# A change to a kernel

A Trainium2 kernel in raw Bass. Each change is traced through the code before it is run; then its result is given, and at the end why.

## The inputs

From the reference program:

~~~python
D_MODEL = 1024
BATCH = 1
SEQ = 512
DEPTH = 1
N_HEADS_A = D_MODEL // 128
HEAD_DIM_A = 64
A_QK_WIDTH = N_HEADS_A * 2 * HEAD_DIM_A
A_V_WIDTH = N_HEADS_A * 2 * HEAD_DIM_A
N_HEADS_B = D_MODEL // 128
DK_B = 128
DV_B = 128
B_QK_WIDTH = N_HEADS_B * DK_B
B_V_WIDTH = N_HEADS_B * DV_B
CONV_B = 4
CHUNK_B = 64
N_BRANCH = 2
D_FF = ((8 * D_MODEL // 3 + 127) // 128) * 128
CONV_FF = 3
D_PLE = 256
N_BUCKETS = 32
MAX_DISTANCE = 128
Q_BLOCK = 128
EPS = 1e-6
NEG_INF = -1e30
SPLITS = (A_QK_WIDTH, A_QK_WIDTH, A_V_WIDTH, B_QK_WIDTH, B_QK_WIDTH, B_V_WIDTH, B_V_WIDTH, N_HEADS_B, N_HEADS_B, N_BRANCH * D_MODEL)
D_IN = sum(SPLITS)
kernel_name = "hybrid_diffattn_gdn_convffn_block"
_drawn_inputs = setup_inputs
def setup_inputs(seed: int = 0) -> dict:
    key = jax.random.key(seed)
    ks = jax.random.split(key, 26)
    f32 = jnp.float32
    nrm = lambda k, shape, s: jax.random.normal(k, shape, f32) * s
    gain = lambda k, shape: 1.0 + 0.02 * jax.random.normal(k, shape, f32)
    dt = jnp.exp(jax.random.uniform(ks[10], (DEPTH, N_HEADS_B), f32, math.log(1e-3), math.log(1e-1)))
    return {
        "x": nrm(ks[0], (BATCH, SEQ, D_MODEL), 1.0),
        "p": nrm(ks[1], (DEPTH, BATCH, SEQ, D_PLE), 1.0),
        "w_in": nrm(ks[2], (DEPTH, D_MODEL, D_IN), D_MODEL ** -0.5),
        "attn_norm": gain(ks[3], (DEPTH, D_MODEL)),
        "qnorm_a": gain(ks[4], (DEPTH, HEAD_DIM_A)),
        "knorm_a": gain(ks[5], (DEPTH, HEAD_DIM_A)),
        "lam_a": nrm(ks[6], (DEPTH, 4, HEAD_DIM_A), 0.1),
        "subln_a": gain(ks[7], (DEPTH, 2 * HEAD_DIM_A)),
        "rel_bias": nrm(ks[8], (N_BUCKETS, N_HEADS_A), 0.3),
        "conv_b": nrm(ks[9], (DEPTH, CONV_B, 2 * B_QK_WIDTH + B_V_WIDTH), CONV_B ** -0.5),
        "a_log_b": jnp.log(jax.random.uniform(ks[11], (DEPTH, N_HEADS_B), f32, 1.0, 16.0)),
        "dt_bias_b": dt + jnp.log(-jnp.expm1(-dt)),
        "onorm_b": gain(ks[12], (DEPTH, DV_B)),
        "w_br_a": nrm(ks[13], (DEPTH, A_V_WIDTH, D_MODEL), A_V_WIDTH ** -0.5),
        "w_br_b": nrm(ks[14], (DEPTH, B_V_WIDTH, D_MODEL), B_V_WIDTH ** -0.5),
        "w_out": nrm(ks[15], (DEPTH, D_MODEL, D_MODEL), D_MODEL ** -0.5),
        "ffn_norm": gain(ks[16], (DEPTH, D_MODEL)),
        "w_up": nrm(ks[17], (DEPTH, D_MODEL, 2 * D_FF), D_MODEL ** -0.5),
        "conv_ff": nrm(ks[18], (DEPTH, CONV_FF, 2 * D_FF), CONV_FF ** -0.5),
        "conv_ff_bias": nrm(ks[19], (DEPTH, 2 * D_FF), 0.01),
        "w_down": nrm(ks[20], (DEPTH, D_FF, D_MODEL), D_FF ** -0.5),
        "ple_norm": gain(ks[21], (DEPTH, D_MODEL)),
        "w_ple_gate": nrm(ks[22], (DEPTH, D_MODEL, D_MODEL), D_MODEL ** -0.5),
        "w_ple_proj": nrm(ks[23], (DEPTH, D_PLE, D_MODEL), D_PLE ** -0.5),
    }
def setup_inputs(seed=0):
    import zlib
    import numpy as np
    out = dict(_drawn_inputs(seed))
    spreads = {}
    factors = {'attn_norm': 3.555,
     'qnorm_a': 7.974,
     'knorm_a': 6.906,
     'subln_a': 52.531,
     'onorm_b': 42.52,
     'ffn_norm': 12.279,
     'conv_ff_bias': 24.311,
     'ple_norm': 200.0,
     'rel_bias': 4.738,
     'p': 8.0,
     'w_ple_gate': 8.0,
     'w_ple_proj': 8.0}
    for name, (base, spread) in spreads.items():
        noise = np.random.default_rng([zlib.crc32(name.encode()), seed]).standard_normal(out[name].shape)
        drawn = base * np.exp(spread * noise) if base else spread * noise
        out[name] = __import__('jax').numpy.asarray(drawn.astype(out[name].dtype))
    for name, factor in factors.items():
        out[name] = (out[name] * factor).astype(out[name].dtype)
    return out
~~~

## The kernel

This version passes the check below. Parts that the changes do not touch are left out, as marked.

~~~python
import math
from contextlib import ExitStack
import numpy as np
import concourse.bass as bass
from concourse import mybir
F32 = mybir.dt.float32
F32R = mybir.dt.float32r
ALU = mybir.AluOpType
ACT = mybir.ActivationFunctionType
AX_X = mybir.AxisListType.X
P = 128
T = 512
NT = T // P
D = 1024
KD = D // P
H = 8
HEAD = 64
LEVELS = (1, 2, 4, 8, 16, 32, 64)
# ... lines 19 to 25 stand in the diff
PLE = 256
KP = PLE // P
PIECE = 2
# ... lines 29 to 35 stand in the diff
CONST_COLS = C_HOT * P + 384
LINE = 384
PA_ATTN, PA_FFN, PA_PLE, PA_CONV, PA_QN, PA_KN, PA_SUB, PA_ON = 0, 8, 16, 24, 120, 121, 122, 123
PA_TAP = (128, 128 + 44, 256)
PA_FBIAS = 256 + 44
def constants():
    c = np.zeros((P, CONST_COLS), np.float32)
    j, i = np.meshgrid(np.arange(P), np.arange(P), indexing="ij")
    def put(n, a):
        c[:, n * P:(n + 1) * P] = a
    put(C_ID, j == i)
    put(C_FLIP, j + i == P - 1)
    put(C_CUM, j <= i)
    put(C_HALF, j // HEAD == i // HEAD)
    put(C_ONES, np.ones((P, P)))
    put(C_MASK, np.where(j <= i, 0.0, NEG))
    j, i = np.arange(P)[:, None] % HEAD, np.arange(HEAD)[None, :]
    for n, m in enumerate(LEVELS[:-1]):
        c[:, C_SMALL + n * HEAD:C_SMALL + (n + 1) * HEAD] = (
            (j // (2 * m) == i // (2 * m)) & (j // m % 2 == 0) & (i // m % 2 == 1))
    c[:, C_SMALL + (NL - 1) * HEAD:C_SMALL + NL * HEAD] = j == i
# ... lines 57 to 65 left out
class Chunk:
    def __init__(self, number, slot, arrival, bank, uses):
        self.number = number
        self.slot = slot
        self.arrival = arrival
        self.bank = bank
        self.uses = uses
class Segment:
    def __init__(self, stream, turns, slots, banks):
        self.first, self.turns, self.slots, self.banks = stream.count, turns, slots, banks
        self.slot0, self.bank0 = dict(stream.slot), dict(stream.bank)
        stream.count += turns * len(slots)
        for s in slots:
            stream.slot[s] = stream.slot.get(s, 0) + turns
        for b in banks:
            stream.bank[b] = stream.bank.get(b, 0) + turns
    def at(self, n, turn=0):
        turn, n = turn + n // len(self.slots), n % len(self.slots)
        s, b = self.slots[n], self.banks[n]
        return Chunk(turn * len(self.slots) + (self.first + n), s,
                     turn * self.slots.count(s) + (self.slot0.get(s, 0) + self.slots[:n].count(s) + 1),
# ... lines 87 to 96 stand in the diff
        self.ba = Segment(self, 1, [0], [0])
        def heads(n):
            k = self.count - 4
            return Segment(self, 1, [(self.count + i) % 4 for i in range(n)], [HEAD_BANKS[(k + i) % 3] for i in range(n)])
        self.first = Segment(self, 1, [1, 2, 3], [1, 0, 2])
# ... lines 102 to 108 stand in the diff
        self.out = Segment(self, KD // 4, slots, four)
        self.up = [None] * 3
        self.down = [None] * 3
        for name, n in FFN_ORDER:
            if name == "up":
                self.up[n] = Segment(self, FFN_PARTS[n] // 2, slots, four)
            else:
                self.down[n] = Segment(self, KD // 4, slots, four)
        self.ple = Segment(self, KD // 2, slots, four)
FFN_PARTS = (8, 8, 6)
FFN_FIRST = (0, 8, 16)
FFN_ORDER = (("up", 0), ("up", 1), ("down", 0), ("up", 2), ("down", 1), ("down", 2))
FFN_HALF = (0, 1, 0)
def build(nc, x, p, w_in, attn_norm, qnorm_a, knorm_a, lam_a, subln_a, rel_bias, conv_b, a_log_b,
          dt_bias_b, onorm_b, w_br_a, w_br_b, w_out, ffn_norm, w_up, conv_ff, conv_ff_bias, w_down,
          ple_norm, w_ple_gate, w_ple_proj, consts, out):
    stream = Stream()
    ctx = ExitStack()
    with ctx:
        def sb(name, shape, dt=F32, stack=ctx):
            return stack.enter_context(nc.sbuf_tensor(name, shape, dt))
        sems = {}
        def sem(name):
# ... lines 132 to 137 left out
        hn_hi = sb("hn_hi", [P, KD, T], F32R)
        hn_lo = sb("hn_lo", [P, KD, T], F32R)
# ... lines 140 to 163 left out
        qa_raw, ka_raw, va_raw, qa, ka, va = (
            sb(n, [P, T], F32, ws) for n in ("qa_raw", "ka_raw", "va_raw", "qa", "ka", "va"))
# ... lines 166 to 170 left out
        x_tok = sb("x_tok", [P, NT, D], F32, first)
# ... lines 172 to 180 left out
        junk = sb("junk", [P, D], F32, first)
# ... lines 182 to 184 left out
        qb, kb0, kb1, vb, zb = (sb(n, [P, T], F32, ws) for n in ("qb", "kb0", "kb1", "vb", "zb"))
        kb = (kb0, kb1)
# ... lines 187 to 206 left out
        x_back = sb("x_back", [P, NT, D], F32, ws)
# ... lines 208 to 211 left out
        late = ExitStack()
        fa_hi = sb("fa_hi", [P, 16, T], F32R, late)
        fa_lo = sb("fa_lo", [P, 16, T], F32R, late)
        sqn = [sb(f"sqn{n}", [P, T], F32, late) for n in range(2)]
        rs = sb("rs", [P, T], F32, late)
        late.close()
        late = ExitStack()
        y_tok = sb("y_tok", [P, NT, D], F32, late)
        yg = sb("yg", [P, T], F32, late)
        yT = [sb(f"yT{n}", [P, T], F32, late) for n in range(2)]
        late.close()
# ... lines 223 to 233 left out
        w_in0, w_up0, w_down0, gate0, proj0 = w_in[0], w_up[0], w_down[0], w_ple_gate[0], w_ple_proj[0]
# ... lines 235 to 253 left out
        def _(sp):
            def load(c, w, col0, k=KD, row0=0):
                if not isinstance(c.number, int):
                    split = sp.to_reg(c.number - 3)
                    sp.wait_ge(sem("consts_in"), 16)
                    sp.wait_ge(low_ready, split)
                elif c.number > 3:
                    sp.wait_ge(low_ready, c.number - 3)
                src = w[row0:row0 + k * P, bass.ds(col0, P)].rearrange("(k p) n -> p k n", p=P)
                sp.dma_start(raw[c.slot][:, 0:k, :], src).then_inc(arrived[c.slot], 16)
# ... lines 264 to 267 left out
            load(stream.ba.at(0), w_in0, COLS["ba"])
            sp.dma_start(hot[:, :], consts[0:33, C_HOT * P:]).then_inc(sem("lines_in"), 16)
            sp.dma_start(tab[0:32, :], rel_bias).then_inc(sem("lines_in"), 16)
            load(stream.first.at(0), w_in0, COLS["qa"])
# ... lines 272 to 274 left out
            for n, name in enumerate(("ka", "va")):
                load(stream.first.at(1 + n), w_in0, COLS[name])
            sp.wait_ge(sem("line_ready"), 1)
            sp.dma_start(dram_line, line[:, :]).then_inc(sem("line_out"), 16)
            sp.wait_ge(sem("line_out"), 16)
            skew = bass.AP(tensor=dram_line.tensor, offset=0, ap=[[1, P], [LINE, H], [1, 256]])
            sp.dma_start(slope[:, :, :], skew).then_inc(sem("slope_in"), 16)
            for n, name in enumerate(LEAD):
                load(stream.lead.at(n), w_in0, COLS[name] + (AHEAD[name] - 1) * P)
            def rows_of(h):
                if h > 0:
                    sp.wait_ge(sem("rows_read"), h)
                    sp.wait_ge(sem("eg"), h)
                src = bass.AP(tensor=dram_rows.tensor, offset=h * P, ap=[[0, P], [H * P, NT], [1, P]])
                sp.dma_start(crow[:, :, :], src).then_inc(sem("rows_in"), 16)
            sp.wait_ge(sem("cum_turned"), 1)
            sp.dma_start(dram_rows, cum_rows[:, :]).then_inc(sem("cum_out"), 16)
            sp.wait_ge(sem("cum_out"), 16)
            rows_of(0)
            for h in range(H - 2):
                for n, name in enumerate(TURN):
                    if n == 3:
                        rows_of(h + 1)
                    load(stream.heads[h].at(n), w_in0, h * P + (COLS[name] + AHEAD[name] * P))
            for n, name in enumerate(LATE):
# ... lines 300 to 306 stand in the diff
                        load(seg.at(q, n), w_in0, n * (2 * P) + (gate + q * P))
                    for q in range(2):
                        load(seg.at(2 + q, n), branch, n * (2 * P) + q * P)
            sp.wait_ge(sem("ob_done"), H + 1)
            for t in range(NT):
                sp.dma_start(x_back[:, t, :], x[0, t * P:(t + 1) * P, :]).then_inc(sem("x_back_in"), 16)
            with sp.Fori(0, KD // 4) as n:
                for q in range(4):
                    load(stream.out.at(q, n), wout0, n * (4 * P) + q * P)
            for name, part in FFN_ORDER:
                if name == "up":
                    with sp.Fori(0, FFN_PARTS[part] // 2) as n:
                        for q in range(4):
                            first = (FFN_FIRST[part] + q // 2) * P + (q % 2) * FF
                            load(stream.up[part].at(q, n), w_up0, n * (2 * P) + first)
                    if part == 0:
                        sp.wait_ge(product_ready, stream.up[0].first)
                        sp.dma_start(p_tok[:, :, :], p[0, 0].rearrange("(t q) c -> q t c", q=P)).then_inc(sem("p_in"), 16)
                else:
                    with sp.Fori(0, KD // 4) as n:
                        for q in range(4):
                            load(stream.down[part].at(q, n), w_down0, n * (4 * P) + q * P,
                                 FFN_PARTS[part], FFN_FIRST[part] * P)
            with sp.Fori(0, KD // 2) as n:
                for q in range(4):
                    c = stream.ple.at(q, n)
                    if q % 2 == 0:
                        load(c, gate0, n * (2 * P) + (q // 2) * P)
                    else:
                        load(c, proj0, n * (2 * P) + (q // 2) * P, KP)
# ... lines 337 to 342 left out
        def _(pool):
            def split(c, k=KD):
                pool.wait_ge(high_ready, c.number + 1)
                for k0 in range(0, k, PIECE):
                    ks = slice(k0, min(k0 + PIECE, k))
                    ins = pool.tensor_tensor(wlo[c.slot][:, ks, :], raw[c.slot][:, ks, :],
                                             whi[c.slot][:, ks, :].bitcast(F32), ALU.subtract)
                ins.then_inc(low_ready, 1)
            def both(c):
                if isinstance(c.number, int):
                    come, multiplied = c.arrival * 16, c.number - 3
                else:
                    come, multiplied = pool.to_reg(c.arrival * 16), pool.to_reg(c.number - 3)
                    pool.wait_ge(sem("consts_in"), 16)
                pool.wait_ge(arrived[c.slot], come)
                if not isinstance(multiplied, int) or multiplied > 0:
                    pool.wait_ge(product_ready, multiplied)
                pool.tensor_copy(whi[c.slot][:, :, :], raw[c.slot][:, :, :]).then_inc(high_ready, 1)
                split(c)
            for c in [stream.ba.at(0)] + [stream.first.at(n) for n in range(3)] + [stream.lead.at(n) for n in range(6)]:
                both(c)
# ... lines 364 to 372 stand in the diff
            for n in range(12, 16):
                split(stream.mix_a.at(n))
            segments = [(stream.mix_b, [KD] * 4), (stream.out, [KD] * 4)]
            for name, part in FFN_ORDER:
                if name == "up":
                    segments.append((stream.up[part], [KD] * 4))
                else:
                    segments.append((stream.down[part], [FFN_PARTS[part]] * 4))
            segments.append((stream.ple, [KD, KP] * 2))
            for seg, ks in segments:
                with pool.Fori(0, seg.turns) as n:
                    for q in range(4):
                        split(seg.at(q, n), ks[q])
        @block.tensor
        def _(pe):
            for name in ("a_turned", "a_scores"):
                pe.sem_inc(sem(name), 1)
            def gemm(c, x_hi, x_lo, k=KD, x0=0, more=None, ready=None):
                pe.wait_ge(low_ready, c.number + 1)
                if not isinstance(c.uses, int) or c.uses > 0:
                    pe.wait_ge(bank_free[c.bank], c.uses)
                acc = bank[c.bank][:, :]
                for i in range(k):
                    if ready is not None:
                        pe.wait_ge(sem(ready[0]), ready[1] + i + 1)
                    for n, (w, xx) in enumerate(((whi, x_hi), (whi, x_lo), (wlo, x_hi))):
                        last = i == k - 1 and n == 2
                        mm = pe.matmul(acc, w[c.slot][:, i, :], xx[:, x0 + i, :],
                                       start=(i == 0 and n == 0), stop=last)
                    if i < k - 1:
                        yield
                if more is not None:
                    mm = more(acc)
                mm.then_inc(product_ready, 1)
                yield
# ... lines 408 to 445 left out
            run(gemm(stream.ba.at(0), hn_hi, hn_lo, ready=("h_split", 0)))
# ... lines 447 to 453 left out
            run(gemm(stream.first.at(0), hn_hi, hn_lo))
# ... lines 455 to 458 left out
            run(gemm(stream.first.at(1), hn_hi, hn_lo))
# ... lines 460 to 463 left out
            run(gemm(stream.first.at(2), hn_hi, hn_lo))
# ... lines 465 to 478 left out
            def scores(h, i):
# ... lines 480 to 484 left out
                for j in range(2):
                    s = slice(64 * j, 64 * j + 64)
                    mm = pe.matmul(bank[3 + j][:, 0:(i + 1) * P], qa[s, i * P:(i + 1) * P],
                                   ka[s, 0:(i + 1) * P], start=True, stop=True)
# ... lines 489 to 494 left out
            def attend(h):
                pe.wait_ge(sem("a_wT"), h * 4 + 4)
                pe.wait_ge(sem("va_ready"), h + 1)
                for t in range(NT):
                    mm = pe.matmul(bank[3][:, t * P:T], va[:, t * P:(t + 1) * P], wT[:, t, t * P:T],
                                   start=(t == 0), stop=(t == NT - 1), skip_group_check=True)
                mm.then_inc(sem("a_out"), 1)
            def k_turn(h):
# ... lines 503 to 505 left out
                for t in range(NT):
                    mm = pe.transpose(tiles(6)[:, t, :], kb[h % 2][:, t * P:(t + 1) * P], ident)
# ... lines 508 to 511 left out
            def turn(h, at, fill, delta=True, attention=True, more_a=True, steps=STEPS):
                a = h + 1
                f = Fill(*fill)
                early, first, second, scan, late = steps[-5:]
# ... lines 516 to 521 left out
                if delta:
                    pe.wait_ge(sem("b_silu"), h * 2 + 2)
                    for t in range(NT):
                        s = slice(t * P, (t + 1) * P)
                        mm = pe.matmul(tiles(7)[:, t, :], kb[h % 2][:, s], kb[h % 2][:, s], start=True, stop=True)
                    mm.then_inc(sem("kk"), 1)
                f.step(early[0])
                if delta:
# ... lines 530 to 532 left out
                    for t in range(NT):
                        s = slice(t * P, (t + 1) * P)
                        mm = pe.matmul(tiles(6)[:, t, :], kb[h % 2][:, s], qb[:, s], start=True, stop=True)
# ... lines 536 to 546 left out
                for n in range(1, NL):
# ... lines 548 to 571 left out
                    if n == 1 and delta:
                        pe.wait_ge(sem("vb_ready"), h + 1)
                        pe.wait_ge(sem("qk_read"), h + 1)
                        for t in range(NT):
                            mm = pe.transpose(tiles(6)[:, t, :], vb[:, t * P:(t + 1) * P], ident)
# ... lines 577 to 592 left out
                for t in range(NT):
                    ts = slice(t * P, (t + 1) * P)
                    if delta and t > 0:
                        pe.wait_ge(sem("state"), h * 3 + t)
                        pe.matmul(tiles(7)[:, t, :], kb[h % 2][:, ts], state[:, :], start=True, stop=True).then_inc(sem("ks"), 1)
# ... lines 598 to 607 left out
                            pe.wait_ge(sem("k_copied"), a + 1)
                        mm = pe.matmul(bank[6][:, ts], us[:, t, :], at_[:, t, :], start=(t == 0), stop=True, skip_group_check=True)
                        if t == NT - 1:
                            mm.then_inc(sem("ob_mm"), 1)
                    f.step(scan[1 + t][1])
                    if t == 0 and attention:
                        attend(a)
                    if t == 2 and attention:
                        pe.wait_ge(sem("oa_sq"), a + 1)
                        pe.matmul(bank[4][:, :], ones, pr[1][:, :], start=True, stop=True).then_inc(sem("oa_sum"), 1)
                for n, name in enumerate(("qa", "ka")):
                    f.step(late[n])
                    if more_a:
                        qk_sum(h + 2, n, at(name))
                f.rest()
            def fill_of(seg, names, h=0):
                return [gemm(seg.at(n, h), hn_hi, hn_lo) for n in range(len(names))]
            def place(seg, names, h=0):
                return lambda name: seg.at(names.index(name), h)
            turn(-1, place(stream.lead, LEAD), fill_of(stream.lead, LEAD), delta=False, steps=STEPS_LEAD)
            for h in range(H - 2):
# ... lines 629 to 635 stand in the diff
                         for q in range(2)]
            turn(H - 1, None, fill, attention=False, more_a=False, steps=STEPS_LAST)
            ob_sum(H - 1)
            def mix(seg, n, hi, lo, ready=None):
                for q in range(2):
                    run(gemm(seg.at(q, n), hn_hi, hn_lo))
                for q in range(2):
                    run(gemm(seg.at(2 + q, n), hi, lo, ready=ready if q == 0 else None))
            with pe.Fori(2, KD // 2) as n:
                mix(stream.mix_a, n, oa_hi, oa_lo)
            mix(stream.mix_b, 0, ob_hi, ob_lo, ready=("o_split", H))
            with pe.Fori(1, KD // 2) as n:
                mix(stream.mix_b, n, ob_hi, ob_lo)
            pe.wait_ge(sem("x_back_in"), 16 * NT)
            def norm_sum(stage):
                pe.wait_ge(sem("n_acc"), (stage + 1) * (KD - 2))
                pe.matmul(bank[4][:, :], ones, rs[:, :], start=True, stop=False)
                pe.wait_ge(sem("n_sq"), (stage + 1) * KD)
                pe.matmul(bank[4][:, :], ones, (sqn[1], tn)[stage][:, :], start=False, stop=True).then_inc(sem("n_sum"), 1)
            for n in range(KD):
                if n >= 2:
# ... lines 657 to 660 left out
                run(gemm(stream.out.at(n % 4, n // 4), mx_hi, mx_lo, ready=("gb_used", 2) if n == 0 else None))
            def first_of(c, stage):
                f = Fill(gemm(c, hn_hi, hn_lo, ready=("n_split", stage * KD)))
# ... lines 664 to 666 left out
            for name, part in FFN_ORDER:
                first_k, k = 8 * FFN_HALF[part], FFN_PARTS[part]
                if name == "up":
                    if part == 0:
                        first_of(stream.up[0].at(0), 0)
                        for q in range(1, 4):
                            run(gemm(stream.up[0].at(q), hn_hi, hn_lo))
                    with pe.Fori(1 if part == 0 else 0, k // 2) as n:
                        for q in range(4):
                            run(gemm(stream.up[part].at(q, n), hn_hi, hn_lo))
# ... lines 677 to 682 left out
                else:
                    pe.wait_ge(sem("fa_lo"), FFN_FIRST[part] + k)
                    with pe.Fori(0, KD // 4) as n:
                        for q in range(4):
                            run(gemm(stream.down[part].at(q, n), fa_hi, fa_lo, k, first_k))
# ... lines 688 to 693 left out
            def ple(n, q):
                if isinstance(n, int) and n + q == 0:
                    first_of(stream.ple.at(0), 1)
                else:
                    run(gemm(stream.ple.at(2 * q, n), hn_hi, hn_lo))
                run(gemm(stream.ple.at(2 * q + 1, n), p_hi, p_lo, KP))
# ... lines 700 to 708 left out
        def _(act):
# ... lines 710 to 739 left out
            for t in range(NT):
# ... lines 741 to 743 left out
                done(nc.scalar.activation(lnx[:, t:t + 1], ss0[:, t:t + 1], ACT.Ln, bias=sm[:, 28:29], scale=1.0 / D),
# ... lines 745 to 747 left out
            for c in range(KD):
                act.wait_ge(sem("x_T"), c + 1)
                done(nc.scalar.activation(hn_hi[:, c, :], bank[IN_BANKS[c % len(IN_BANKS)]][:, :], ACT.Copy,
# ... lines 751 to 766 left out
            def v_copy(h):
                act.wait_ge(sem("va_T"), h + 1)
                done(nc.scalar.activation(va[:, :], bank[4][:, :], ACT.Copy), "va_ready", h + 1)
# ... lines 770 to 807 left out
            def first_tap(h, n, c):
# ... lines 809 to 816 left out
                done(nc.scalar.activation((qb, kb[h % 2], vb)[n][:, :], bank[c.bank][:, :], ACT.Copy,
                                          scale=col(PA_CONV + 72 + 8 * n, h)), f"tap{n}", h + 1)
            def silu_exp(h, n):
# ... lines 820 to 827 left out
                link(nc.scalar.activation(s, (qb, kb[h % 2], vb)[n][:, :], ACT.Exp, scale=-1.0))
                sigmoid(s, f"b_sigmoid{n}", h + 1)
            def gate_z(h, c, attention):
                s = silu[1][:, :]
                act.wait_ge(product_ready, c.number + 1)
                if h > 0:
                    act.wait_ge(sem("ob_scaled"), h)
                nc.scalar.activation(zb[:, :], bank[c.bank][:, :], ACT.Copy)
                if attention:
                    act.wait_ge(sem("b_silu"), (h + 1) * 2 + 2)
                else:
                    act.wait_ge(sem("zb_ready"), h)
                done(nc.scalar.activation(s, bank[c.bank][:, :], ACT.Exp, scale=-1.0), bank_free[c.bank], c.uses + 1)
                sigmoid(s, "z_sigmoid", h + 1)
            def square_q(h):
# ... lines 843 to 845 left out
                link(nc.scalar.activation(sqb[h % 2][:, :], qb[:, :], ACT.Square))
# ... lines 847 to 866 left out
            def turn(h, at, delta=True, attention=True, more_a=True):
# ... lines 868 to 876 left out
                if attention:
                    keep_w(a, 0)
                    first_tap(a, 0, at("qb"))
                    softmax(a, 1)
                for n in range(1, NL):
# ... lines 882 to 886 left out
                            act.wait_ge(sem("xt"), h * NL + NL - 1)
                            done(nc.scalar.activation(xf[UP, :, UP], xt[UP, :, :], ACT.Copy), "xf", h + 1)
                    if attention:
                        if n == 2:
                            keep_w(a, 1)
                            silu_exp(a, 0)
                        if n == 3:
                            softmax(a, 2)
                            first_tap(a, 1, at("kb"))
                            act.wait_ge(sem("rows_in"), 16 * (a + 1))
                            if delta:
                                act.wait_ge(sem("qeg"), h + 1)
                            nc.scalar.activation(egl[:, a % 2, :, :], crow[:, :, P - 1:P], ACT.Exp)
                            done(nc.scalar.activation(eg[:, :, :], crow[:, :, :], ACT.Exp), "eg", a + 1)
                            square_q(a)
                        if n == 4:
                            act.wait_ge(sem("rows_read"), a + 1)
                            done(nc.scalar.activation(dec[:, :, :], dec[:, :, :], ACT.Exp), "dec", a + 1)
                            keep_w(a, 2)
                        if n == 5:
                            silu_exp(a, 1)
                            softmax(a, 3)
                        if n == 6:
                            first_tap(a, 2, at("vb"))
# ... lines 911 to 917 stand in the diff
                if attention:
                    k_copy(a)
                    keep_w(a, 3)
                    v_copy(a)
                    silu_exp(a, 2)
                    act.wait_ge(sem("a_out"), a + 1)
                    done(nc.scalar.activation(pr[1][:, :], bank[3][:, :], ACT.Square), "oa_sq", a + 1)
                    k_norm(a)
                    if delta and more_a:
                        gate_z(h, at("zb"), attention)
                    if more_a:
                        prep_qk(h + 2, 0, at("qa"))
                    act.wait_ge(sem("oa_sum"), a + 1)
                    rsqrt(pr[1][:, :], bank[4][:, :], 1.0 / P, ("oa_ln", "oa_r"), a + 1)
                    if not more_a:
                        gate_z(h, at("zb"), attention)
                if more_a:
                    prep_r(h + 2, 0, at("qa"))
                    prep_qk(h + 2, 1, at("ka"))
                if delta:
                    act.wait_ge(sem("ob_mm"), h + 1)
                    if h > 0:
                        act.wait_ge(sem("ob_done"), h + 1)
                    done(nc.scalar.activation(sqo[:, :], bank[6][:, :], ACT.Square), "ob_sq", h + 1)
                if more_a:
                    prep_r(h + 2, 1, at("ka"))
                    prep_v(h + 2, at("va"))
            def gate_a(n):
                c, g = stream.mix_a.at(n % 2, n // 2), sqr[n % 2][:, :]
                act.wait_ge(product_ready, c.number + 1)
                if n >= 2:
                    act.wait_ge(sem("ga_used"), n - 1)
                done(nc.scalar.activation(g, bank[c.bank][:, :], ACT.Exp, scale=-1.0), bank_free[c.bank], c.uses + 1)
                link(nc.scalar.activation(g, g, ACT.Ln, bias=sm[:, 29:30]))
                done(nc.scalar.activation(g, g, ACT.Exp, scale=-1.0), "ga_made", n + 1)
            def place(seg, names, h=0):
                return lambda name: seg.at(names.index(name), h)
            turn(-1, place(stream.lead, LEAD), delta=False)
# ... lines 956 to 962 stand in the diff
            for k in range(H):
                done(nc.scalar.activation(ob_hi[:, k, :], o_b[:, k, :], ACT.Copy), "o_high", H + k + 1)
            act.wait_ge(low_ready, stream.mix_a.at(3, 2).number)
            def mix(seg, n, made, used, ahead):
                for q in range(2):
                    c = seg.at(q, n)
                    act.wait_ge(product_ready, c.number + 1)
                    act.wait_ge(sem(used), n * 2 + (q - 1 + ahead))
                    done(nc.scalar.activation(sg[q][:, :], bank[c.bank][:, :], ACT.Sigmoid), bank_free[c.bank], c.uses + 1)
                    act.sem_inc(sem(made), 1)
                    high(seg.at(q + 3, n))
                for q in range(2, 4):
                    high(seg.at(q + 3, n))
            with act.Fori(2, KD // 2) as n:
                mix(stream.mix_a, n, "ga_made", "ga_used", 0)
            act.wait_ge(sem("ga_used"), KD)
            with act.Fori(0, KD // 2) as n:
                mix(stream.mix_b, n, "gb_made", "gb_used", 2)
            def split_x1(stage, n, gain):
                act.wait_ge(sem("x1_ready"), stage * KD + n + 1)
                done(nc.scalar.activation(hn_hi[:, n, :], x1[:, n, :], ACT.Copy, scale=pt[:, gain + n:gain + n + 1]),
# ... lines 984 to 991 left out
            def norm_r(stage):
                act.preload_act_table_set("natural_log_exp_and_others")
                act.wait_ge(sem("n_sum"), stage + 1)
                rsqrt(rs[:, :], bank[4][:, :], 1.0 / D, ("n_ln", "n_r"), stage + 1)
# ... lines 996 to 1038 left out
        def _(dve):
# ... lines 1040 to 1080 left out
            for c in range(KD):
                dve.wait_ge(sem("h_high"), c + 1)
                done(V.scalar_tensor_tensor(out=hn_lo[:, c, :], in0=bank[IN_BANKS[c % len(IN_BANKS)]][:, :],
                                            scalar=pt[:, PA_ATTN + c:PA_ATTN + c + 1],
                                            in1=hn_hi[:, c, :].bitcast(F32), op0=ALU.mult, op1=ALU.subtract),
# ... lines 1086 to 1121 left out
            def prep(h, n):
                dve.wait_ge(sem("a_r"), h * 2 + (n + 1))
                dve.wait_ge(sem("a_scores"), h * 4 + 1)
                done(V.scalar_tensor_tensor(out=(qa, ka)[n][:, :], in0=(qa_raw, ka_raw)[n][:, :],
# ... lines 1126 to 1147 left out
            def conv(h, n, c):
                y, src = (qb, kb[h % 2], vb)[n], bank[c.bank]
# ... lines 1150 to 1162 left out
            def finish_silu(h, n):
                y = (qb, kb[h % 2], vb)[n]
# ... lines 1165 to 1199 left out
            def turn(h, at, delta=True, attention=True, more_a=True):
                a = h + 1
                if attention:
                    maxima(a, 0)
                if not delta:
                    link(V.memset(xf[UP, :, LOW], 0.0))
                if delta:
                    dve.wait_ge(sem("kk"), h + 1)
                    dve.wait_ge(sem("dec"), h + 1)
                    V.tensor_tensor(lt6[:, :, :], tiles(7)[LOW, :, UP], dec[LOW, :, UP], ALU.mult)
                    V.tensor_tensor(lt[LOW, :, :], tiles(7)[LOW, :, LOW], dec[LOW, :, LOW], ALU.mult)
                    link(V.tensor_tensor(lt[UP, :, :], tiles(7)[UP, :, UP], dec[UP, :, UP], ALU.mult))
                    done(V.tensor_tensor(ct[0][:, :, :], lt[:, :, :], first_mask[:, :, :], ALU.mult), "ct", h * (NL - 1) + 1)
                    make_ct(h, 1)
                    done(V.tensor_tensor(xt[:, :, :], first_x[:, :, :], ct[0][:, :, :], ALU.subtract), "xt", h * NL + 1)
                    done(V.transpose(flat(xi), flat(xt)), "xi", h * (NL - 1) + 1)
                if attention:
                    combine(a, 0)
                if delta:
                    dve.wait_ge(sem("qk"), h + 1)
                    done(V.tensor_tensor(flat(at_), bank[6][:, :], flat(dec), ALU.mult), "qk_read", h + 1)
                    dve.wait_ge(sem("eg"), h + 1)
                    done(V.tensor_tensor(flat(qeg), qb[:, :], flat(eg), ALU.mult), "qeg", h + 1)
                    done(V.tensor_tensor(kdec[:, :, :], kT[:, :, :], gcols(G_KD, h).to_broadcast([P, NT, P]), ALU.mult),
                         "kb_read", h + 1)
                if not attention:
                    low_a(range(4))
                if attention:
                    maxima(a, 1)
                for n in range(1, NL):
                    if delta:
                        if n < NL - 2:
                            make_ct(h, n + 1)
                        if n == NL - 1:
                            V.tensor_copy(xf[LOW, :, LOW], xt[LOW, :, :])
                        dve.wait_ge(sem("level_vt"), h * (NL - 1) + n)
                        if n < NL - 1:
                            done(V.tensor_tensor(xi[:, :, :], xi[:, :, :], packed(5), ALU.subtract),
                                 "xi", h * (NL - 1) + (n + 1))
                            if n < NL - 2:
                                done(V.transpose(flat(xt), flat(xi)), "xt", h * NL + (n + 1))
                            else:
                                link(V.transpose(xt[0:32, :, 32:64], xi[32:64, :, 0:32]))
                                done(V.transpose(xt[64:96, :, 32:64], xi[96:128, :, 0:32]), "xt", h * NL + (n + 1))
                        else:
                            done(V.tensor_scalar(xf[LOW, :, UP], packed(5, 1, part=LOW), -1.0, None, ALU.mult),
                                 "xt", h * NL + NL)
                    if n == 1:
                        if attention:
                            combine(a, 1)
                            steps(conv(a, 0, at("qb")))
                    if n == 2:
                        if delta:
                            dve.wait_ge(sem("vb_T"), h + 1)
                            done(V.tensor_tensor(vbt[:, :, :], tiles(6), kroot[:, :, :].to_broadcast([P, NT, P]),
                                                 ALU.mult), "turned_read", h + 1)
                        if attention:
                            maxima(a, 2)
                            steps(finish_silu(a, 0))
                    if n == 3 and attention:
                        decay(a)
                        combine(a, 2)
                    if n == 4 and attention:
                        steps(conv(a, 1, at("kb")))
                        maxima(a, 3)
                    if n == 5 and attention:
                        steps(finish_silu(a, 1))
                        combine(a, 3)
                    if n == 6 and h > 0:
                        finish_ob(h - 1)
                    if not attention:
                        if n in (1, 2):
                            low_a(range(2 * n + 2, 2 * n + 4))
                        if n in (4, 5):
                            mix_a(n - 4, stream.mix_a.at(2 + n - 4), sqr[n - 4])
                side = []
                if attention:
                    side = conv(a, 2, at("vb"))
                if delta and not attention:
                    side = side + [lambda: finish_z(h)]
                if delta:
                    dve.wait_ge(sem("v_mm"), h * NT + 1)
                    done(V.tensor_copy(us[:, 0, :], tiles(7)[:, 0, :]), "vnew", h * NT + 1)
                for t in range(NT):
                    if delta and t > 0:
                        dve.wait_ge(sem("ks"), h * 3 + t)
                        done(V.scalar_tensor_tensor(out=vbt[:, t, :], in0=tiles(7)[:, t, :],
                                                    scalar=gates[:, G_EXP, t, h:h + 1], in1=vbt[:, t, :],
                                                    op0=ALU.mult, op1=ALU.subtract), "v_rest", h * 3 + t)
                        dve.wait_ge(sem("v_mm"), h * NT + t + 1)
                        done(V.tensor_scalar(us[:, t, :], tiles(7)[:, t, :], -1.0, None, ALU.mult), "vnew", h * NT + t + 1)
                    if side:
                        side.pop(0)()
                    if delta and t < NT - 1:
                        dve.wait_ge(sem("kv"), h * 3 + (t + 1))
                        if t == 0:
                            done(V.tensor_copy(state[:, :], bank[5][:, 0:P]), "state", h * 3 + 1)
# ... lines 1297 to 1313 left out
                if more_a:
                    prep(h + 2, 0)
                if delta:
                    dve.wait_ge(sem("ob_sq"), h + 1)
                    done(V.scalar_tensor_tensor(out=dyn(o_b, h), in0=bank[6][:, :], scalar=col(PA_ON), in1=zb[:, :],
# ... lines 1319 to 1321 left out
                if more_a:
                    prep(h + 2, 1)
            def finish_z(h):
                dve.wait_ge(sem("z_sigmoid"), h + 1)
                done(V.tensor_tensor(zb[:, :], zb[:, :], silu[1][:, :], ALU.mult), "zb_ready", h + 1)
            def low_a(chunks):
                for k in chunks:
                    dve.wait_ge(sem("o_high"), k + 1)
                    done(V.tensor_tensor(oa_lo[:, k, :], o_a[:, k, :], oa_hi[:, k, :].bitcast(F32), ALU.subtract),
                         "o_split", k + 1)
            def mix_a(n, c, gate):
# ... lines 1333 to 1336 left out
            def place(seg, names, h=0):
                return lambda name: seg.at(names.index(name), h)
# ... lines 1339 to 1343 left out
            turn(-1, place(stream.lead, LEAD), delta=False)
            for h in range(H - 2):
                turn(h, place(stream.heads[h], TURN))
            turn(H - 2, place(stream.late, LATE), more_a=False)
            turn(H - 1, None, attention=False, more_a=False)
            finish_ob(H - 1)
            mix_a(2, stream.mix_a.at(2, 1), sqr[0])
            mix_a(3, stream.mix_a.at(3, 1), sqr[1])
# ... lines 1352 to 1355 left out
            def mix_a_turn(n):
                for q in range(2):
                    mix_a(n * 2 + (4 + q), stream.mix_a.at(2 + q, n + 2), sg[q])
# ... lines 1359 to 1372 left out
            def low(stage, c, gain):
                dve.wait_ge(sem("n_high"), stage * KD + c + 1)
                done(V.scalar_tensor_tensor(out=hn_lo[:, c, :], in0=x1[:, c, :], scalar=pt[:, gain + c:gain + c + 1],
                                            in1=hn_hi[:, c, :].bitcast(F32), op0=ALU.mult, op1=ALU.subtract),
# ... lines 1377 to 1487 left out
def kernel(**inputs):
# ... lines 1489 to 1495 left out
    args.append(nc.dram_tensor("out_0", (1, T, D), F32, kind="ExternalOutput").ap())
# ... lines 1497 to 1499 left out
~~~

## The check

Each version is built for the chip and then run in the instruction-level simulator with its race detector on. The run must end, and the outputs must be finite and agree with the reference within bounds. A version can fail by a data race, a semaphore race, a deadlock, NaN or inf, wrong values, a read of memory that it has not written, or a refusal by the build. The simulator fills memory that was never written with NaN and refuses most reads of bytes that still belong to an earlier tile.

## Change 1, to the kernel above

~~~diff
--- before.py
+++ after.py
@@ -19,7 +19,7 @@
 NL = len(LEVELS)
 STEPS = ((3, 2, 1, 1, 2), (2,) * 6, (1, 1, 1, 1, 1, 1), (3, (1, 1), (1, 1, 1), (1, 1, 1), (1, 1, 1)), (3, 6))
 STEPS_LEAD = (4, (5, 1, 1, 1, 2), (2, 1, 3, 2, 2, 2), (2, 0, 2, 0, 2, 0), (2, (1, 1), (1, 1), (1, 1), (1, 1)), (0, 1))
-STEPS_LATE = ((4, 2, 1, 1, 2), (2,) * 6, (0, 0, 0, 0, 0, 0), (2, (1, 0), (1, 0, 1), (1, 0, 1), (1, 0, 1)), (0, 0))
+STEPS_LATE = ((3, 2, 1, 1, 2), (2,) * 6, (2, 2, 1, 1, 1, 1), (3, (1, 0), (1, 0, 1), (1, 0, 1), (1, 0, 1)), (0, 1))
 STEPS_LAST = ((4, 4, 4, 2, 2), (3,) * 6, (3, 3, 3, 3, 3, 3), (3, (1, 1), (1, 1, 2), (1, 1, 2), (1, 1, 2)), (0, 0))
 FF = 2816
 KF = FF // P
@@ -29,7 +29,7 @@
 EPS = 1e-6
 NEG = -1e30
 LAM_INIT = 0.8 - 0.6 * math.exp(0.0)
-COLS = {"qa": 0, "ka": D, "va": 2 * D, "qb": 3 * D, "kb": 4 * D, "vb": 5 * D, "zb": 6 * D,
+COLS = {"qa": 0, "ka": D, "va": 2 * D, "qb": 3 * D, "kb": 4 * D, "vb": 5 * D, "zb": 6 * D, "zl": 6 * D,
         "ba": 7 * D, "g0": 7 * D + 16, "g1": 8 * D + 16}
 C_ID, C_FLIP, C_CUM, C_HALF, C_ONES, C_MASK, C_LEVEL, C_HOT = 0, 1, 2, 3, 4, 5, 6, 10
 C_SMALL = C_LEVEL * P
@@ -87,10 +87,9 @@
                      b, turn * self.banks.count(b) + (self.bank0.get(b, 0) + self.banks[:n].count(b)))
 TURN = ("qb", "kb", "vb", "zb", "qa", "ka", "va")
 LEAD = ("qb", "kb", "vb", "qa", "ka", "va")
-LATE = ("qb", "kb", "vb", "zb")
-LAST = ("zb",)
+LATE = ("qb", "kb", "vb", "zb", "zl")
 HEAD_BANKS = (1, 0, 2)
-AHEAD = {"qa": 2, "ka": 2, "va": 2, "qb": 1, "kb": 1, "vb": 1, "zb": 0}
+AHEAD = {"qa": 2, "ka": 2, "va": 2, "qb": 1, "kb": 1, "vb": 1, "zb": 0, "zl": 1}
 class Stream:
     def __init__(self):
         self.count, self.slot, self.bank = 0, {}, {3: 1}
@@ -102,7 +101,6 @@
         self.lead = heads(len(LEAD))
         self.heads = [heads(len(TURN)) for _ in range(H - 2)]
         self.late = heads(len(LATE))
-        self.last = heads(len(LAST))
         slots, four = [(self.count + i) % 4 for i in range(4)], [0, 1, 2, 3]
         self.mix_a = Segment(self, KD // 2, slots, [2, 1, 0, 3])
         self.mix_b = Segment(self, KD // 2, slots, four)
@@ -300,7 +298,6 @@
                 if n == 1:
                     rows_of(H - 1)
                 load(stream.late.at(n), w_in0, COLS[name] + (H - 2 + AHEAD[name]) * P)
-            load(stream.last.at(0), w_in0, COLS["zb"] + (H - 1) * P)
             for seg, gate, branch in ((stream.mix_a, COLS["g0"], bra0), (stream.mix_b, COLS["g1"], brb0)):
                 with sp.Fori(0, KD // 2) as n:
                     for q in range(2):
@@ -364,9 +361,8 @@
             for h in range(H - 2):
                 for n in range(7):
                     both(stream.heads[h].at(n))
-            for n in range(4):
+            for n in range(len(LATE)):
                 both(stream.late.at(n))
-            both(stream.last.at(0))
             for n in range(8 + 3):
                 both(stream.mix_a.at(n))
             split(stream.mix_a.at(8 + 3))
@@ -629,7 +625,7 @@
                 turn(h, place(stream.heads[h], TURN), fill_of(stream.heads[h], TURN))
             turn(H - 2, place(stream.late, LATE), fill_of(stream.late, LATE), more_a=False, steps=STEPS_LATE)
             pe.wait_ge(sem("oa_done"), H + 1)
-            fill = [gemm(stream.last.at(0), hn_hi, hn_lo)]
+            fill = []
             for n in range(2):
                 fill += [gemm(stream.mix_a.at(q, n), hn_hi, hn_lo) for q in range(2)]
                 fill += [gemm(stream.mix_a.at(2 + q, n), oa_hi, oa_lo, ready=("o_split", 0) if n + q == 0 else None)
@@ -911,7 +907,7 @@
                     if n in (1, 3) and not attention:
                         gate_a(n // 2)
                     if n == 2 and not attention:
-                        gate_z(h, at("zb"), attention)
+                        gate_z(h, at("zl"), attention)
                 if not attention:
                     gate_a(2)
                     gate_a(3)
@@ -956,7 +952,7 @@
             for h in range(H - 2):
                 turn(h, place(stream.heads[h], TURN))
             turn(H - 2, place(stream.late, LATE), more_a=False)
-            turn(H - 1, place(stream.last, LAST), attention=False, more_a=False)
+            turn(H - 1, place(stream.late, LATE), attention=False, more_a=False)
             ob_r(H - 1)
             act.wait_ge(sem("ob_done"), H + 1)
             act.wait_ge(sem("ga_used"), 4)
~~~

### Trace

1. The hunks in order.
- `STEPS_LATE`: fill steps that the tensor engine takes in `turn(H - 2)`. It touches no buffer directly.
- `COLS`: new key `"zl"`, the same column base as `"zb"`.
- `LATE` gains `"zl"`, `LAST` goes, and `AHEAD["zl"] = 1`. This touches chunk numbers, slots and banks.
- `Stream`: `self.last` removed.
- sp: the separate load for `last` removed; the loop over `LATE` carries it.
- pool: `both` over five late chunks, with the separate one removed.
- pe: the fill of `turn(H - 1)` loses its first gemm, and the late fill gains one. This touches banks 0 to 3 and `product_ready`.
- act: `gate_z(h, at("zl"), attention)` in the last turn, and `place(stream.late, LATE)` is passed there.

2. Do numbers, slots or banks move? `ba` is chunk 0, `first` 1 to 3, `lead` 4 to 9, and six heads of 7 give 10 to 51. `late` starts at 52, so k = 48. Slots are 0,1,2,3,0 and banks are `HEAD_BANKS[(48+i)%3]` = 1,0,2,1,0. The old `last` was chunk 56, slot 0, k = 52, `HEAD_BANKS[1]` = 0. The new `late.at(4)` is chunk 56, slot 0, bank 0. Its uses count is `bank0[0]` + 1, which the old segment had already folded into its starting count. `mix_a` still starts at 57. Identical.

3. Does the load fetch the right columns? `COLS[name] + (H - 2 + AHEAD[name]) * P` gives 6D + 7P for `zl`, and the old line gave `COLS["zb"] + (H - 1) * P` = 6D + 7P. `rows_of(H - 1)` is still at n == 1. The load waits `low_ready` 53. The pool's `both` sequence is still 52 to 56, then mix_a. Nothing changed in order.

4. Does `turn(H - 2)` on the tensor engine still progress? A gemm with k = 8 yields eight times, so five gemms are 40 steps. The new `STEPS_LATE` has 9 early, 12 in `first`, 8 in `second`, 3+1+2+2+2 = 10 in `scan`, and 1 late: 40 in all. Chunk 56 starts at step 33, in the scan, and waits for bank 0 to be freed from chunk 53 (`kb`). That release belongs to head work ahead of the scan: act calls `first_tap(a, 1, at("kb"))` at n == 3 and dve calls `conv(a, 1, at("kb"))` at n == 4. Chunk 54 (`vb`) ends at step 24, before n = 6 if `first` and `second` both belong to the level loop, and act needs it at n == 6. Chunk 55 starts at step 25 and needs bank 1, released by `conv(a, 0, ...)` at n == 1. No cycle here.

5. Does act use a wrong chunk in the last turn? With `attention=False, more_a=False`, the `at("zb")` calls all lie under `if attention`. Only `at("zl")` is evaluated, giving chunk 56. Its wait `product_ready >= 57` is met by the end of turn H-2, and nothing else takes bank 0 in the stream before chunk 59. The data in bank 0 survives until `gate_z` reads it.

6. Now the last turn's fill, whose `STEPS_LAST` is unchanged: early 4+4+4+2+2 = 16, then 3 in `first` and 3 in `second` for each of n = 1..6. Before, the order was chunk 56 (steps 1-8), 57 (9-16), 58 (17-24), 59 (25-32). After, 57 is steps 1-8, 58 is 9-16 and 59 is 17-24. Everything is eight steps earlier relative to the level loop. Chunk 59 is `mix_a.at(2, 0)`, bank 0, and carries `ready=("o_split", 0)`, so its i-th step waits `o_split >= i + 1`.

7. Which fill step falls where? There is one `for n in range(1, NL)` loop on pe, and `first` and `second` have six entries each for its six trips. Cumulative counts after the change: n = 1 `first` is 17-19 (i = 0,1,2), n = 1 `second` is 20-22 (i = 3,4,5), n = 2 `first` is 23-25 (i = 6, 7 of chunk 59, then chunk 60).

8. Who supplies `o_split` in that turn? On dve, `low_a(range(4))` precedes the loop and gives 4. At n = 1, `low_a(range(2 * n + 2, 2 * n + 4))` covers 4 and 5, giving 6. At n = 2 it covers 6 and 7, giving 8. Both come after `dve.wait_ge(sem("level_vt"), h * (NL - 1) + n)` of the same n. Steps i = 4, 5 at n = 1 `second` need 5 and 6, which dve gives once level_vt of n = 1 is done. Step i = 6 at n = 2 `first` needs 7, which dve gives only after level_vt of n = 2.

9. Is level_vt of n = 2 issued before or after that fill step? The lines 548 to 571 are left out. The name pair and the two step lists indicate a first product, filler, then a second product that signals `level_vt`, then filler. In that order pe sits in `wait_ge(o_split, 7)` ahead of the matmul that dve waits on: pe waits for dve and dve waits for pe. Before the change i = 6 was step 31, at n = 3 `first` (steps 29-31), with level_vt of n = 2 already issued; the old alignment had room.

10. The second resource of chunk 59 is bank 0. `gemm` waits `bank_free[c.bank] >= c.uses` at its first step, now step 17, in n = 1 `first`. The release is made by `gate_z(h, at("zl"), attention)`, placed at act's `n == 2`. Before, step 25 fell in n = 2 `first`, level with act's n == 2. Now pe at n = 1 waits for act to reach n = 2. Act's level work at 882-886 is largely left out. If act evacuates the first product of each level there, it cannot finish n = 2 without pe products issued after the blocked wait. In that case the block comes even earlier than in step 9, at n = 1. TensorE's queue can pull weight loads ahead, but the Trainium skill states that matmuls start and complete in program order, so nothing slips past the blocked wait.

11. Does anything else release bank 0 early? `gate_z` also waits for `ob_scaled` and `zb_ready` of earlier heads, which come from turn H-2. `finish_ob(h - 1)` on dve is at n == 6 and frees no stream bank in the printed lines. `gate_a` releases banks 2 and 1 only.

12. The last fill now holds 8 gemms = 64 steps, while `STEPS_LAST` asks 16+36+17 = 69. Whether `Fill.step` tolerates exhaustion is in left-out lines and decides nothing here.

13. Weighing. Renaming, columns, numbers, slots and uses all close. The fault is the shift of chunk 59 by eight steps without moving the release of bank 0 (act n == 2) or the `o_split` 7 and 8 (dve n == 2). Two separate wait cycles point the same way, and both are independent of timing. They rest on the placement of the `first` steps before the level's second product, which is not printed. The forecast is a hang in the last turn.

Verdict before the run: it deadlocks (chance of passing: 14 in 100).

### Result

The version deadlocked.

~~~text
DeadlockException: Deadlock detected!
simulate(): machine quiescent with 13 timeline(s) still parked — deadlock:
  Core 0: PE waits for ACT, ACT waits for PE.
  The program has branches, so an instruction said to be still to come may never run.
  Core 0: PE is stuck at I-4728 (EventSemaphore, just before kernel.py:396): bank_read0 (Sem107) is 19 and must be >= 20. ACT I-8263 (Activation, kernel.py:836) would add 1, but comes 3 instructions after I-8257, where ACT is stuck; 23 more instructions would add to it.
  Core 0: ACT is stuck at I-8257 (Activation, kernel.py:881): level_u (Sem167) is 43 and must be >= 44. PE I-4778 (Matmult, kernel.py:551) would add 1, but comes 41 instructions after I-4728, where PE
~~~

## Trying a fix

Step 10 found it: chunk 59, now first stepped at n = 1, needs bank_read0 20, which `gate_z(h, at("zl"), attention)` gives behind level_u 44 = 7 * 6 + 2, still unissued. `STEPS_LAST` kept sixteen early steps after `fill = []` removed eight; taking eight off there realigns the rest.

~~~diff
--- before.py
+++ after.py
@@ -21,5 +21,5 @@
 STEPS_LEAD = (4, (5, 1, 1, 1, 2), (2, 1, 3, 2, 2, 2), (2, 0, 2, 0, 2, 0), (2, (1, 1), (1, 1), (1, 1), (1, 1)), (0, 1))
 STEPS_LATE = ((3, 2, 1, 1, 2), (2,) * 6, (2, 2, 1, 1, 1, 1), (3, (1, 0), (1, 0, 1), (1, 0, 1), (1, 0, 1)), (0, 1))
-STEPS_LAST = ((4, 4, 4, 2, 2), (3,) * 6, (3, 3, 3, 3, 3, 3), (3, (1, 1), (1, 1, 2), (1, 1, 2), (1, 1, 2)), (0, 0))
+STEPS_LAST = ((2, 2, 2, 1, 1), (3,) * 6, (3, 3, 3, 3, 3, 3), (3, (1, 1), (1, 1, 2), (1, 1, 2), (1, 1, 2)), (0, 0))
 FF = 2816
 KF = FF // P
~~~

Chunk 57 fills the eight early steps, 58 takes 9 to 16, and 59 starts at 17, the third step of `first` at n = 2, as before the change; the `o_split` waits regain their old places too. The request falls to 61 of 64 steps, leaving three to `rest()`, as 69 of 72 did. Chunk 57 still starts at `early[0]`, which the failing run got past. The remaining risk is a race or wrong value hidden behind the hang. Chance of passing: 91 in 100.

The patched version passed the check.

The run confirms the realignment: with eight early steps taken off, the last turn ends and the outputs agree; the patched version was not run on a chip. The patch cures the fault, since every wait stays and the release of bank 0 again precedes its need. The whole change is kept. What it gives up is filler: the early part of the last turn now has 8 gemm steps to interleave instead of 16.

## Why change 1 failed

The rule comes from the code and the message: a wait cannot be met by an instruction that is queued behind it, or behind another engine's wait that itself needs an instruction queued behind the first. Here PE waits for `bank_read0` 20, ACT's release of it is queued behind ACT's wait for `level_u` 44, and the matmul that gives `level_u` 44 is queued behind PE's wait. Before the change the eight z steps at the head of the fill kept chunk 59 back until trip n = 2. A chip would hang too; the Trainium skill's page on debugging hangs lists unsatisfiable semaphore waits as a cause.

The trace in hindsight. The forecast was right. Step 10 decided it; the result supplies act's unprinted wait on `level_u`.

Step 13 is false in "They rest on the placement of the `first` steps before the level's second product". The bank cycle needs only that step 17 falls in trip n = 1, before any product of n = 2; that holds wherever `first` stands in the trip.

Step 9's `o_split` cycle did rest on left-out lines and was not reached, since PE stopped at step 17, before step 23. In the patched version step 23, which waits for `o_split` 7, is again in `first` of n = 3, after the products of n = 2. The pass therefore does not show whether that cycle was real.

To carry over. When a gemm is taken out of a fill whose step list stays, recount the step and loop trip at which each later gemm starts. Compare each bank wait and `ready` wait with the trip in which the other engine releases it.
